# A change to a kernel

A Trainium2 kernel in Tile. Each change is traced through the code before it is run; then its result is given, and at the end why.

## The inputs

From the reference program:

~~~python
D_MODEL = 1024
BATCH = 1
SEQ = 1024
DEPTH = 1
CHUNK = 64
N_META = 16
D_MIX = D_MODEL
D_ATTN = D_MIX // 2
HEAD_DIM = 64
N_HEADS = D_ATTN // HEAD_DIM
D_POOL = D_MIX - D_ATTN
POOL_WINDOWS = (2, 4, 8, 16)
N_POOL_GROUPS = len(POOL_WINDOWS)
POOL_GROUP_DIM = D_POOL // N_POOL_GROUPS
D_IN = 3 * D_ATTN + N_HEADS + D_POOL
D_FF = ((8 * D_MODEL + 3 * 256 - 1) // (3 * 256)) * 256
Q_BLOCK = 128
EPS = 1e-6
kernel_name = "hymba_fox_poolformer_block"
_drawn_inputs = setup_inputs
def setup_inputs(seed: int = 0) -> dict:
    key = jax.random.key(seed)
    ks = jax.random.split(key, 16)
    x = jax.random.normal(ks[0], (BATCH, SEQ, D_MODEL), jnp.float32)
    meta_tokens = jax.random.normal(ks[1], (N_META, D_MODEL), jnp.float32)
    norm1_w = 1.0 + 0.05 * jax.random.normal(ks[2], (DEPTH, D_MODEL), jnp.float32)
    w_in = jax.random.normal(ks[3], (DEPTH, D_MODEL, D_IN), jnp.float32) * D_MODEL ** -0.5
    w_in = w_in.at[:, :, 3 * D_ATTN:3 * D_ATTN + N_HEADS].multiply(0.1)
    b_fgate = 2.0 + 2.0 * jax.random.uniform(ks[4], (DEPTH, N_HEADS), jnp.float32)
    q_norm_w = 1.0 + 0.05 * jax.random.normal(ks[5], (DEPTH, HEAD_DIM), jnp.float32)
    k_norm_w = 1.0 + 0.05 * jax.random.normal(ks[6], (DEPTH, HEAD_DIM), jnp.float32)
    w_pool = jax.random.normal(ks[7], (DEPTH, N_POOL_GROUPS, POOL_GROUP_DIM, POOL_GROUP_DIM),
                               jnp.float32) * POOL_GROUP_DIM ** -0.5
    pool_scale = 1.0 + 0.1 * jax.random.normal(ks[8], (DEPTH, D_POOL), jnp.float32)
    w_out = jax.random.normal(ks[9], (DEPTH, D_MIX, D_MODEL), jnp.float32) * D_MIX ** -0.5
    norm2_w = 1.0 + 0.05 * jax.random.normal(ks[10], (DEPTH, D_MODEL), jnp.float32)
    w_gate = jax.random.normal(ks[11], (DEPTH, D_MODEL, D_FF), jnp.float32) * D_MODEL ** -0.5
    w_up = jax.random.normal(ks[12], (DEPTH, D_MODEL, D_FF), jnp.float32) * D_MODEL ** -0.5
    w_down = jax.random.normal(ks[13], (DEPTH, D_FF, D_MODEL), jnp.float32) * D_FF ** -0.5
    return {"x": x, "meta_tokens": meta_tokens, "norm1_w": norm1_w, "w_in": w_in,
            "b_fgate": b_fgate, "q_norm_w": q_norm_w, "k_norm_w": k_norm_w,
            "w_pool": w_pool, "pool_scale": pool_scale, "w_out": w_out,
            "norm2_w": norm2_w, "w_gate": w_gate, "w_up": w_up, "w_down": w_down}
def setup_inputs(seed=0):
    import zlib
    import numpy as np
    out = dict(_drawn_inputs(seed))
    spreads = {}
    factors = {'q_norm_w': 6.835, 'k_norm_w': 6.639}
    for name, (base, spread) in spreads.items():
        noise = np.random.default_rng([zlib.crc32(name.encode()), seed]).standard_normal(out[name].shape)
        drawn = base * np.exp(spread * noise) if base else spread * noise
        out[name] = __import__('jax').numpy.asarray(drawn.astype(out[name].dtype))
    for name, factor in factors.items():
        out[name] = (out[name] * factor).astype(out[name].dtype)
    return out
~~~

## The kernel

This version passes the check below. Parts that the changes do not touch are left out, as marked.

~~~python
from contextlib import ExitStack
import concourse.bass as bass
import concourse.tile as tile
from concourse import mybir
from concourse._compat import with_exitstack
FT = mybir.dt.float32
FR = mybir.dt.float32r
AF = mybir.ActivationFunctionType
OP = mybir.AluOpType
AX = mybir.AxisListType
D = 1024
KT = D // 128
META = 16
SEQ = 1024
L = META + SEQ
NH = 8
HD = 64
NP = NH // 2
FF = 2816
NF = FF // 128
ST = 9
EPS = 1e-6
BIG = 1e30
CH3 = ((0, 348), (348, 346), (694, 346))
CHQ = ((16, 512), (528, 512))
PRE = 0
VC, VK = 768, 6
RA, LW = 10, 4
NB = (3, 6)
CW, KW, SW, W1 = 2, 2, 3, 3
TL = (2, 3)
NKEEP = 16
LL, LS = 4, 2
LA = 3
MAXN = {0: (2, 0, 0), 1: (0, 2, 2, 2, 2, 2, 2)}
SUBV = 2
MID = 1
AGE = 2
FILL = [0] * 8 + [14 / 40] * 8
@with_exitstack
def block_kernel(ctx, tc, hT, n1w, w_f, w_v, w_u, w_qk, b_f, qnw, knw, w_pool, pscale, w_out, n2w, w_g, w_up, w_d, outT):
    nc = tc.nc
    U = ctx.enter_context(tc.tile_pool(name="U", bufs=1))
    DR = ctx.enter_context(tc.tile_pool(name="DR", bufs=1, space=bass.MemoryType.DRAM))
    PSP = ctx.enter_context(tc.tile_pool(name="PSP", bufs=8, space=bass.MemoryType.PSUM))
    ctx.enter_context(tc.manual_schedule())
    NU, NHS, NAUX = 40, 12, 3
    cnt = [0]
    def nm(s):
        cnt[0] += 1
        return f"{s}_{cnt[0]}"
    def ut(cols, dt=FT, s="u"):
        return U.tile([128, cols], dt, tag="u", bufs=NU, padded_shape=None, name=nm(s))
    def hs(cols, dt=FT, s="h"):
        return U.tile([128, cols], dt, tag="hs", bufs=NHS, name=nm(s))
    def ps(s="ps"):
        return PSP.tile([128, 512], FT, tag="ps", name=nm(s))
    def const(shape, dt, s):
        return U.tile(shape, dt, name=s, bufs=1)
    def f(ap):
        return ap.bitcast(FT)
    mm = nc.tensor.matmul
    V, A, G = nc.vector, nc.scalar, nc.gpsimd
    def table(i):
        A.add_instruction(mybir.InstLoadActFuncSet(name=nc.get_next_instruction_name(), engine=mybir.EngineType.Activation,
                                                   act_func_set_id=i, ins=[], outs=[]))
    onesf = const([128, 128], FT, "onesf")
    G.memset(onesf, 1.0)
    identf = hs(128, FT, "identf")
    G.affine_select(identf, onesf, pattern=[[1, 128]], compare_op=OP.is_equal, fill=0.0, base=0, channel_multiplier=-1)
    ident = const([128, 128], FR, "ident")
    V.tensor_copy(ident, identf)
    ones = const([128, 128], FR, "ones")
    V.tensor_copy(ones, onesf)
    tri = const([128, 128], FT, "tri")
    G.affine_select(tri, onesf, pattern=[[1, 128]], compare_op=OP.is_ge, fill=0.0, base=0, channel_multiplier=-1)
    bones = const([128, 128], FR, "bones")
    G.memset(f(bones), 0.0)
    for i in range(2):
        V.tensor_copy(bones[64 * i:64 * i + 64, 64 * i:64 * i + 64], onesf[64 * i:64 * i + 64, 0:64])
    maskA = const([128, 128], FR, "maskA")
    maskf = hs(128, FT, "maskf")
    G.memset(maskf, 0.0)
    G.affine_select(maskf, maskf, pattern=[[1, 128]], compare_op=OP.is_ge, fill=-BIG, base=0, channel_multiplier=-1)
    V.tensor_copy(maskA, maskf)
    maskB = const([128, 512], FT, "maskB")
    G.memset(maskB, 0.0)
    G.affine_select(maskB[:, 384:], maskB[:, 384:], pattern=[[-1, 128]], compare_op=OP.is_ge, fill=-BIG, base=0, channel_multiplier=1)
    sel = const([16, 8], FT, "sel")
    V.tensor_copy(sel, onesf[:16, :8])
    G.affine_select(sel, sel, pattern=[[1, 8]], compare_op=OP.is_equal, fill=0.0, base=0, channel_multiplier=-1)
    sel2 = hs(8, FT, "sel2")
    G.affine_select(sel2[:16], onesf[:16, :8], pattern=[[1, 8]], compare_op=OP.is_equal, fill=0.0, base=8, channel_multiplier=-1)
    V.tensor_add(sel, sel, sel2[:16])
    n1 = const([128, KT], FT, "n1")
    n2 = const([128, KT], FT, "n2")
    qw = const([128, 1], FT, "qw")
    kw = const([128, 1], FT, "kw")
    psc = const([128, 4], FT, "psc")
    bfg = const([128, NH], FT, "bfg")
    nc.sync.dma_start(n1, n1w)
    def split_w(stage, cols, mk, he, le):
        h, l = mk(cols, FR, "wh"), mk(cols, FR, "wl")
        if he is A:
            A.activation(h, stage, AF.Copy)
        else:
            he.tensor_copy(h, stage)
        le.tensor_tensor(l, stage, f(h), op=OP.subtract)
        return h, l
    def load(src, cols, mk, eng=None):
        t = mk(cols, FT, "wst")
        (eng or nc.sync).dma_start(t, src)
        return t
    def aux(cols, dt=FT, s="ax"):
        return U.tile([128, cols], dt, tag="aux", bufs=NAUX, name=nm(s))
    def rsqrt_newton(g, t, tmp, e1=None):
        (e1 or V).tensor_tensor(tmp, t, g, op=OP.mult)
        V.scalar_tensor_tensor(tmp, tmp, -0.5, g, op0=OP.mult, op1=OP.mult)
        V.scalar_tensor_tensor(g, tmp, 1.5, g, op0=OP.add, op1=OP.mult)
    table(6)
    xh, xl = [], []
    sqacc = None
    wfs = const([128, KT, 16], FR, "wfs")
    fg_ps = [ps("fg") for _ in CH3]
    k0_ps = [ps("k0") for _ in CH3]
    wv = []
    def prep_v(i):
        s = load(w_v[:, 2 * i:2 * i + 2, :].rearrange("p k f -> p (k f)"), 1024, aux)
        h, l = ut(1024, FR, "wh"), ut(1024, FR, "wl")
        A.activation(h[:, :VC], s[:, :VC], AF.Copy)
        if VC < 1024:
            V.tensor_copy(h[:, VC:], s[:, VC:])
        V.tensor_tensor(l, s, f(h), op=OP.subtract)
        wv.append((h, l))
    wk0s = aux(1024, FT, "wk0s")
    wk0 = w_qk[1].rearrange("p k f -> p (k f)")
    wk0h, wk0l = ut(1024, FR, "wh"), ut(1024, FR, "wl")
    def wk0_split(W):
        A.activation(wk0h[:, W], wk0s[:, W], AF.Copy)
        V.tensor_tensor(wk0l[:, W], wk0s[:, W], f(wk0h)[:, W], op=OP.subtract)
    A.dma_start(wk0s[:, :128], wk0[:, :128])
    A.dma_start(wk0s[:, 128:], wk0[:, 128:])
    wf = hs(KT * 8, FT, "wf")
    A.dma_start(wf, w_f.rearrange("p k f -> p (k f)"))
    for k in range(KT):
        xs = ut(L, FT, "xs")
        if k == 0:
            for o, n in CH3:
                nc.sync.dma_start(xs[:, o:o + n], hT[:, 0, o:o + n])
        else:
            nc.sync.dma_start(xs, hT[:, k, :])
        if k == 0:
            wk0_split(slice(0, 128))
            wf3 = wf.rearrange("p (k f) -> p k f", k=KT)
        h, l = ut(L, FR, "xh"), ut(L, FR, "xl")
        for o, n in CH3 if k == 0 else [(0, L)]:
            A.activation(h[:, o:o + n], xs[:, o:o + n], AF.Copy, scale=n1[:, k:k + 1])
            V.scalar_tensor_tensor(l[:, o:o + n], xs[:, o:o + n], n1[:, k:k + 1], f(h)[:, o:o + n], op0=OP.mult, op1=OP.subtract)
            if k == 0 and o == 0:
                V.tensor_copy(wfs[:, :, 0:8], wf3)
                V.tensor_tensor(wfs[:, :, 8:16], wf3, f(wfs)[:, :, 0:8], op=OP.subtract)
        xh.append(h)
        xl.append(l)
        if k == 0:
            wk0_split(slice(128, 1024))
            sqacc = ut(L, FT, "sqacc")
            A.activation(sqacc, xs, AF.Square)
        else:
            sq = ut(L, FT, "sq")
            A.activation(sq, xs, AF.Square)
            G.tensor_tensor(sqacc, sqacc, sq, op=OP.add)
        s0, s1 = k == 0, k == KT - 1
        W = slice(128 * k, 128 * k + 128)
# ... lines 174 to 180 left out
        if k == 3:
            for t, src in ((n2, n2w), (psc, pscale), (bfg, bass.AP(tensor=b_f.tensor, offset=b_f.offset, ap=[[0, 128], [1, NH]]))):
                A.dma_start(t, src)
            for t, src in ((qw, qnw), (kw, knw)):
                for i in range(2):
                    A.dma_start(t[64 * i:64 * i + 64], src)
        if k >= VK:
            prep_v(k - VK)
    V.tensor_scalar(kw, kw, 8.0, None, op0=OP.mult)
# ... lines 190 to 192 left out
    for c, (o, n) in enumerate(CH3):
        A.activation(fgT[:16, o:o + n], fg_ps[c][:16, :n], AF.Copy)
    v32 = [ut(1024, FT, "v32") for _ in range(5)]
    rcol = const([128, ST], FT, "rcol")
    def v_mm(j):
        sz = min(128, L - 128 * j)
        T = slice(128 * j, 128 * j + sz)
        p = ps("v")
        for k in range(KT):
            vh, vl = wv[k // 2]
            W = slice(512 * (k % 2), 512 * (k % 2) + 512)
            mm(p[:sz], xh[k][:, T], vh[:, W], start=k == 0, stop=False)
            mm(p[:sz], xh[k][:, T], vl[:, W], start=False, stop=False)
            mm(p[:sz], xl[k][:, T], vh[:, W], start=False, stop=k == KT - 1)
        return p
    def v_evac(j, p):
        sz = min(128, L - 128 * j)
        A.activation(v32[j // 2][:sz, 512 * (j % 2):512 * (j % 2) + 512], p[:sz], AF.Copy, scale=rcol[:sz, j:j + 1])
    vp = v_mm(0)
    acch, accl = split_w(sqacc, L, ut, A, V)
# ... lines 213 to 216 left out
        sz = min(128, L - 128 * j)
# ... lines 218 to 225 left out
    A.activation(rcol, qcol, AF.Ln)
    A.activation(rcol, rcol, AF.Exp, scale=-0.5)
    rsqrt_newton(rcol, qcol, rtmp)
    for c, (o, n) in enumerate(CH3):
# ... lines 230 to 235 left out
    def qk_evac(p, n, cols, w, out):
        h, l, s = hs(n, FR, "sqh"), hs(n, FR, "sql"), hs(n, FT, "sq")
        A.activation(h, p[:, :n], AF.Square)
        A.activation(s, p[:, :n], AF.Square)
        V.tensor_tensor(l, s, f(h), op=OP.subtract)
        def rest():
# ... lines 242 to 246 left out
            A.activation(g, t, AF.Ln)
            A.activation(g, g, AF.Exp, scale=-0.5)
            G.tensor_tensor(s2, t, g, op=OP.mult)
            def last():
                V.scalar_tensor_tensor(s2, s2, -0.5, g, op0=OP.mult, op1=OP.mult)
                V.scalar_tensor_tensor(g, s2, 1.5, g, op0=OP.add, op1=OP.mult)
                V.scalar_tensor_tensor(out, p[:, :n], w, g, op0=OP.mult, op1=OP.mult)
            later.append(last)
        later.append(rest)
    def run_later(now):
        for g in now:
            g()
# ... lines 259 to 266 left out
    KAT = []
    def gates():
# ... lines 269 to 275 left out
        pz3 = pz[:, :72].rearrange("p (j h) -> p j h", h=8)
        V.tensor_tensor(z3[:, 0:8], pz3[:, 0:8], rcol[:, 0:8, None].to_broadcast([128, 8, 8]), op=OP.mult)
        V.tensor_tensor(z3[:16, 8:9], pz3[:16, 8:9], rcol[:16, 8:9, None].to_broadcast([16, 1, 8]), op=OP.mult)
        V.tensor_tensor(z3, z3, bfg[:, None, :].to_broadcast([128, ST, 8]), op=OP.add)
        mn, d = hs(72, FT, "mn"), hs(72, FT, "d")
        V.tensor_scalar(mn, z, 0.0, None, op0=OP.min)
        V.scalar_tensor_tensor(d, mn, 2.0, z, op0=OP.mult, op1=OP.subtract)
        A.activation(d, d, AF.Exp)
        table(5)
        A.activation(d, d, AF.Ln, bias=1.0)
        table(6)
        lf = hs(72, FT, "lf")
        V.tensor_tensor(lf, mn, d, op=OP.subtract)
        yield
        pl, pt = ps("cl"), ps("ct")
        mm(pl[:, :72], tri, lf, start=True, stop=True)
        mm(pt[:, :72], onesf, lf, start=True, stop=True)
        tot, pre = hs(72, FT, "tot"), hs(72, FT, "pre")
        A.activation(tot, pt[:, :72], AF.Copy)
        V.memset(pre[:, 0:8], 0.0)
        for j in range(1, ST):
# ... lines 297 to 299 left out
        c3 = cum.rearrange("p (j h) -> p j h", h=8)
        KAT.append(ut(L, FR, "kat"))
        kaf = hs(32 * ST, FR, "ka")
        ka4 = kaf.rearrange("p (j h e) -> p j h e", h=8, e=4)
        V.tensor_copy(ka4[:, :, :, 2:4], onesf[:, None, 0:16].to_broadcast([128, ST, 16]).rearrange("p j (h e) -> p j h e", e=2))
        V.tensor_scalar(ka4[:, :, :, 0:1], c3[:, :, :, None], -1.0, None, op0=OP.mult)
        V.scalar_tensor_tensor(ka4[:, :, :, 1:2], c3[:, :, :, None], -1.0, f(ka4)[:, :, :, 0:1], op0=OP.mult, op1=OP.subtract)
        yield
        pk = None
        for j in range(ST):
# ... lines 310 to 312 left out
            o = 128 * (j % 4)
            nc.tensor.transpose(pk.bitcast(FR)[:32, o:o + sz], kaf[:sz, 32 * j:32 * j + 32], ident[:sz, :sz])
            if j % 4 == 3 or j == ST - 1:
                A.activation(KAT[0][:32, 512 * (j // 4):512 * (j // 4) + o + sz], pk[:32, :o + sz], AF.Copy)
        yield
    order = [("q", 0)] + [(c, i) for i in range(1, NP - 1) for c in "kq"]
    order += [("u", g) for g in (3, 2, 1, 0)] + [("k", NP - 1), ("q", NP - 1)]
    staged = []
    def load_w(x):
        c, i = order[x]
        return load((w_u[i] if c == "u" else w_qk[2 * i + (c == "k")]).rearrange("p k f -> p (k f)"), 1024, aux)
    gt = gates()
    for j in range(2, ST):
# ... lines 326 to 330 left out
        if j == 2:
            A.activation(rb, qrow, AF.Ln)
            A.activation(rb, rb, AF.Exp, scale=-0.5)
            rtm = ut(L, FT, "rtm")
            rsqrt_newton(rb, qrow, rtm)
# ... lines 336 to 340 left out
    def proj_mm(w, o, n):
        wh, wl = w
        p = ps("pj")
        for k in range(KT):
            W = slice(128 * k, 128 * k + 128)
            mm(p[:, :n], wh[:, W], xh[k][:, o:o + n], start=k == 0, stop=False)
            mm(p[:, :n], wl[:, W], xh[k][:, o:o + n], start=False, stop=False)
            mm(p[:, :n], wh[:, W], xl[k][:, o:o + n], start=False, stop=k == KT - 1)
        return p
    pooled, late_u, psplit = [None] * 4, [], {}
    def pool(g, u):
        src = u
        for i in range(g + 1):
            w = 1 << i
            lo = 2 * w - 1
            dst = ut(L, FT, "uw")
            G.tensor_tensor(dst[:, lo:], src[:, lo:], src[:, lo - w:L - w], op=OP.add)
            src = dst
        pooled[g] = u[:, META:]
        def last():
            V.scalar_tensor_tensor(pooled[g], src[:, META:], 1.0 / (2 << g), pooled[g], op0=OP.mult, op1=OP.subtract)
        late_u.append(last)
    v_evac(ST - 1, vp)
    for x, (c, i) in enumerate(order):
        if x + 2 < len(order):
            staged.append(load_w(x + 2))
        if c == "u":
            t = ut(L, FT, "u")
        else:
            t = ut(L if c == "k" else SEQ, FT, c + "32")
            (k32 if c == "k" else q32)[i] = t
        if x + 1 == len(order):
            now, later[:] = later[:], []
# ... lines 374 to 377 left out
            for k in range(KT):
                W = slice(128 * k, 128 * k + 128)
# ... lines 380 to 393 left out
            break
        for o, n in CHQ if c == "q" else CH3:
            p = proj_mm(wcur, o, n)
            if o < 512 and n + o < 600 and x + 1 < len(order):
                wnext = split_w(staged.pop(0), 1024, ut, A, V)
            now, later[:] = later[:], []
            if o > 512 and late_u:
                late_u.pop(0)()
            if c == "u":
                V.tensor_tensor(t[:, o:o + n], p[:, :n], rb[:, o:o + n], op=OP.mult)
            else:
                a = o - META if c == "q" else o
                qk_evac(p, n, slice(o, o + n), kw if c == "k" else qw, t[:, a:a + n])
            run_later(now)
        if c == "u":
            pool(i, t)
        wcur = wnext
    mixp = [None] * 4
    def pool_map(g):
        ph, pl = psplit[g]
        h, l = ut(SEQ, FR, "mph"), ut(SEQ, FR, "mpl")
        W = slice(128 * g, 128 * g + 128)
        for b in range(2):
            S = slice(512 * b, 512 * b + 512)
            p = ps("pm")
            mm(p, wph[:, W], ph[:, S], start=True, stop=False)
            mm(p, wpl[:, W], ph[:, S], start=False, stop=False)
            mm(p, wph[:, W], pl[:, S], start=False, stop=True)
            A.activation(h[:, S], p, AF.Copy, scale=psc[:, g:g + 1])
            V.scalar_tensor_tensor(l[:, S], p, psc[:, g:g + 1], f(h)[:, S], op0=OP.mult, op1=OP.subtract)
        mixp[g] = (h, l)
    h2 = [None] * KT
    mixa = []
    def out_mm(mix, w, half):
        p = ps("o")
        S = slice(512 * half, 512 * half + 512)
        n = len(mix)
        for k in reversed(range(n)):
            h, l = mix[k]
            W = slice(128 * k, 128 * k + 128)
            mm(p, w[0][:, W], h[:, S], start=k == n - 1, stop=False)
            mm(p, w[1][:, W], h[:, S], start=False, stop=False)
            mm(p, w[0][:, W], l[:, S], start=False, stop=k == 0)
        return p
    fill_q = []
    split_done = []
    jobs = []
    def out_load(x):
        mix_of, ks, m, first = jobs[x]
        n = 128 * sum(k1 - k0 for k0, k1 in ks)
        s, o = (hs if n <= 512 else aux)(n, FT, "wos"), 0
        for k0, k1 in ks:
            nc.sync.dma_start(s[:, o:o + 128 * (k1 - k0)], w_out[m, :, k0:k1, :].rearrange("p k f -> p (k f)"))
            o += 128 * (k1 - k0)
        return s
    def h_load(x):
        if x < len(jobs) and jobs[x][3] and h2[jobs[x][2]] is None:
            h2[jobs[x][2]] = ut(SEQ, FT, "h2")
            nc.sync.dma_start(h2[jobs[x][2]], hT[:, jobs[x][2], META:])
    def out_split(s):
        n = s.shape[1]
        if n > 512:
            return split_w(s, n, aux, A, G)
        t = aux(2 * n, FR, "wo")
        h, l = t[:, :n], t[:, n:]
        A.activation(h, s, AF.Copy)
        G.tensor_tensor(l, s, f(h), op=OP.subtract)
        return h, l
    wo = {}
    def fill(n):
        while n and fill_q and fill_q[0][0] <= len(split_done):
            fill_q.pop(0)[1]()
            n -= 1
    def out_job(x, b, p=None):
        mix_of, ks, m, first = jobs[x]
        if b == 0:
            if x not in wo:
                wo[x] = out_split(out_load(x))
            for y in (x + 1, x + 2):
                if y < len(jobs) and y not in wo:
                    wo[y] = out_load(y)
            h_load(x)
            h_load(x + 1)
        p = out_mm(mix_of(), wo[x], b) if p is None else p
        S = slice(512 * b, 512 * b + 512)
        V.tensor_tensor(h2[m][:, S], p, h2[m][:, S], op=OP.add)
        if b == 1:
            wo.pop(x)
        elif x + 1 < len(jobs):
            wo[x + 1] = out_split(wo[x + 1])
    def out_fill(need, mix_of, ks, ms, first):
        for m in ms:
            x = len(jobs)
            jobs.append((mix_of, ks, m, first))
            fill_q.extend([(need, lambda x=x: out_job(x, 0)), (need, lambda x=x: out_job(x, 1))])
    vhb = []
    for i in range(2):
        vhb.append([ut(192 * nj, FR, "vh").rearrange("p (j c) -> p j c", c=192) for nj in (5, 4)])
        for t, nj in zip(vhb[i], (5, 4)):
            V.tensor_copy(t[:, :, 64:128], onesf[:, None, 0:64].to_broadcast([128, nj, 64]))
    Mc = [const([128, 4, 68], FR, f"Mc{i}") for i in range(2)]
    for t in Mc:
        G.memset(f(t), 0.0)
        V.tensor_copy(t[:, :, 64:66], onesf[:, 0:8].rearrange("p (a e) -> p a e", e=2))
    heads = {}
    SE = V
    def stack(h):
        q, k = q32[h // 2], k32[h // 2]
        dma = nc.sync.dma_start
        T, B = slice(0, 64), slice(64, 128)
        R, O = (T, B) if h % 2 == 0 else (B, T)
        t = []
        def start():
            t.extend([ut(SEQ, FR, "Q1"), ut(SEQ, FR, "Q2"), ut(L, FR, "K1"), ut(L, FR, "K2")])
            dma(f(t[1])[64:66], f(KAT[0])[4 * h + 2:4 * h + 4, :SEQ])
            dma(f(t[3])[64:68], f(KAT[0])[4 * h:4 * h + 4])
        def kc(o, n):
            C = slice(o, o + n)
            A.activation(t[2][R, C], k[R, C], AF.Copy)
            dma(f(t[3])[T, C], f(t[2])[R, C])
            if h % 2:
                dma(f(t[2])[T, C], f(t[2])[B, C])
        def qc(o, n):
            C = slice(o, o + n)
            A.activation(t[0][R, C], q[R, C], AF.Copy)
            dma(f(t[0])[O, C], f(t[0])[R, C])
        def ql(o, n):
            C = slice(o, o + n)
            SE.tensor_tensor(t[1][T, C], q[R, C], f(t[0])[R, C], op=OP.subtract)
        def kl(o, n):
            C = slice(o, o + n)
            SE.tensor_tensor(t[2][B, C], k[R, C], f(t[2])[R, C], op=OP.subtract)
            if o:
                heads[h] = tuple(t)
        bg.extend([start, lambda: kc(0, 520), lambda: kc(520, 520), lambda: qc(0, 512), lambda: qc(512, 512),
                   lambda: ql(0, 512), lambda: kl(0, 520), lambda: ql(512, 512), lambda: kl(520, 520)])
    def vsplit(h):
        for j, a, e in ((0, 0, 2), (2, 0, 2), (4, 0, 1), (5, 1, 2), (6, 0, 2), (8, 0, 1)):
            def piece(j=j, a=a, e=e):
                sz = min(128, L - 128 * j)
                src = v32[j // 2].rearrange("p (a c) -> p a c", c=512)[:sz, a:e, 64 * h:64 * h + 64]
                t, J = vhb[h % 2][j // 5], slice(j % 5, j % 5 + e - a)
                A.activation(t[:sz, J, 0:64], src, AF.Copy)
                G.tensor_tensor(t[:sz, J, 128:192], src, f(t)[:sz, J, 0:64], op=OP.subtract)
            bg.append(piece)
    bg = []
    def background(n):
        while n and bg:
            bg.pop(0)()
            n -= 1
    mparts = {}
    def mx_steps(h, b):
        Q1, Q2, K1, K2 = heads[h]
        mp = U.tile([128, 4, 3], FT, tag="mp", bufs=3, name=nm("mp"))
        mparts[h, b] = mp
        V.memset(mp, -3e38)
        steps = []
        for a in range(4):
            i = 4 * b + a
            T = slice(128 * i, 128 * i + 128)
            Ls = META + 128 * (i + 1)
            nch = -(-Ls // 512)
            sizes = {1: [Ls], 2: [Ls // 2] * 2, 3: [348, 346, 346]}[nch]
            o = 0
            for c, n in enumerate(sizes):
                def step(T=T, o=o, n=n, a=a, c=c, last=c == nch - 1):
                    p = ps("s")
                    mm(p[:, :n], Q1[:, T], K1[:, o:o + n], start=True, stop=False)
                    mm(p[:, :n], Q2[0:66, T], K2[0:66, o:o + n], start=False, stop=True)
                    if last:
                        V.tensor_tensor_reduce(p[:, :n], p[:, :n], maskB[:, 512 - n:], 1.0, -3e38, OP.add, OP.max,
                                               accum_out=mp[:, a, c:c + 1])
                    else:
                        V.tensor_reduce(mp[:, a, c:c + 1], p[:, :n], op=OP.max, axis=AX.X)
                steps.append(step)
                o += n
        return steps
    mcount = [0]
    def mt(h, b):
        Q2 = heads[h][1]
        mc = Mc[mcount[0] % 2]
        mcount[0] += 1
        mx = U.tile([128, 4], FT, tag="mx", bufs=3, name=nm("mx"))
        V.tensor_reduce(mx, mparts[h, b], op=OP.max, axis=AX.X)
        V.tensor_scalar(mc[:, :, 66:67], mx[:, :, None], -1.0, None, op0=OP.mult)
        V.scalar_tensor_tensor(mc[:, :, 67:68], mx[:, :, None], -1.0, f(mc)[:, :, 66:67], op0=OP.mult, op1=OP.subtract)
        def fin():
            p = ps("mt")
            for a in range(4):
                nc.tensor.transpose(p.bitcast(FR)[:68, 128 * a:128 * a + 128], mc[:, a, :], ident)
            A.activation(Q2[64:68, 512 * b:512 * b + 512], p[64:68], AF.Copy)
        return fin
    a32 = {}
    def sp_steps(h, b):
        Q1, Q2, K1, K2 = heads[h]
        vb = vhb[h % 2]
        last_j = 4 if b == 0 else ST - 1
        state = {}
        def cols_of(j):
            lo = 128 * j - META - 512 * b
            return lo, max(lo, 0)
        def front(js, g):
            p = ps("st")
            p32, ph = ut(512, FT, "p32"), hs(512, FR, "ph")
            g["p32"], g["ph"], g["parts"] = p32, ph, []
            o = 0
            for j in js:
                sz = min(128, L - 128 * j)
                lo, c0 = cols_of(j)
                n = 512 - c0
                T, F = slice(128 * j, 128 * j + sz), slice(512 * b + c0, 512 * b + 512)
                x0 = c0 - lo
                nx = min(n, 128 - x0)
                mm(p[:sz, o:o + n], K1[:, T], Q1[:, F], start=True, stop=False)
                if nx > 0:
                    mm(p[:sz, o:o + nx], ident[:sz, :sz], maskA[:sz, x0:x0 + nx], start=False, stop=False)
                mm(p[:sz, o:o + n], K2[:68, T], Q2[:68, F], start=False, stop=True)
                if g["parts"] and g["parts"][-1][0] == sz:
                    g["parts"][-1][2] = o + n
                else:
                    g["parts"].append([sz, o, o + n])
                o += n
            for sz, o0, o1 in g["parts"]:
                A.activation(ph[:sz, o0:o1], p[:sz, o0:o1], AF.Exp)
                A.activation(p32[:sz, o0:o1], p[:sz, o0:o1], AF.Exp)
        def mid(g, sub):
            ph, pl, p32 = g["ph"], hs(512, FR, "pl"), g["p32"]
            g["P"] = ph, pl
            for sz, o0, o1 in g["parts"]:
                sub.tensor_tensor(pl[:sz, o0:o1], p32[:sz, o0:o1], f(ph)[:sz, o0:o1], op=OP.subtract)
        def back(js, g):
            if js[0] == 0:
                state["pv"] = ps("pv")
            pv = state["pv"]
            ph, pl = g["P"]
            o = 0
            for j in js:
                sz = min(128, L - 128 * j)
                lo, c0 = cols_of(j)
                n = 512 - c0
                v = vb[j // 5][:sz, j % 5]
                mm(pv[:, c0:], v[:, 0:128], ph[:sz, o:o + n], start=j == 0, stop=False)
                mm(pv[:64, c0:], v[:, 128:192], ph[:sz, o:o + n], start=False, stop=False)
                mm(pv[:, c0:], v[:, 0:128], pl[:sz, o:o + n], start=False, stop=j == last_j)
                o += n
        N, Dn = slice(0, 64), slice(64, 128)
        def end_a():
            pv = state["pv"]
            r = state["r"] = ut(512, FT, "r")
            A.activation(r[Dn], pv[Dn], AF.Ln)
            A.activation(r[Dn], r[Dn], AF.Exp, scale=-1.0)
        def end_b():
            pv, r = state["pv"], state["r"]
            if h % 2 == 0 and b == 0:
                a32[h // 2] = ut(SEQ, FT, "a32")
            V.tensor_tensor(pv[Dn], pv[Dn], r[Dn], op=OP.mult)
            V.scalar_tensor_tensor(r[N], pv[Dn], 2.0, r[Dn], op0=OP.subtract, op1=OP.mult)
            E = slice(64 * (h % 2), 64 * (h % 2) + 64)
            V.scalar_tensor_tensor(a32[h // 2][E, 512 * b:512 * b + 512], pv[N], -1.0, r[N], op0=OP.mult, op1=OP.mult)
            if h % 2:
                if b == 0:
                    mixa.append((ut(SEQ, FR, "mh"), ut(SEQ, FR, "ml")))
                mh, ml = mixa[h // 2]
                S = slice(512 * b, 512 * b + 512)
                def piece():
                    A.activation(mh[:, S], a32[h // 2][:, S], AF.Copy)
                    (V if h == NH - 1 else G).tensor_tensor(ml[:, S], a32[h // 2][:, S], f(mh)[:, S], op=OP.subtract)
                bg.extend([piece] + [lambda: None] * 6 + [lambda: split_done.append(h)])
        groups = ((0,), (1,), (2, 3, 4)) if b == 0 else ((0,), (1,), (2,), (3,), (4,), (5,), (6, 7, 8))
        out = []
        for x, js in enumerate(groups):
            g = {}
            out.append((lambda js=js, g=g: front(js, g), lambda sub, g=g: mid(g, sub), lambda js=js, g=g: back(js, g),
                        (end_a, end_b) if x == len(groups) - 1 else None))
        return out
    units = [(h, b) for h in range(NH) for b in range(2)]
    out_fill(0, lambda: mixp, ((4, 8),), range(0, 8), True)
    wo0 = out_load(0)
    out_fill(4, lambda: mixa[0:2], ((0, 2),), range(0, 8), False)
    wo[0] = out_split(wo0)
    h_load(0)
    wo[1] = out_load(1)
    for g in (3, 2, 1, 0):
        pool_map(g)
    stack(0)
    for x in range(2):
        fill(1)
        background(3)
        now, later[:] = later[:], []
        run_later(now)
    background(4)
    vsplit(0)
    for _ in range(7):
        fill(1)
        background(2)
    stack(1)
    for s in mx_steps(*units[0]):
        s()
        background(2)
    fin = mt(*units[0])
    fill(2)
    fin()
    acc = [None, None]
    wc = []
    def wc_prep(i):
        s = hs(512, FT, "wos")
        nc.sync.dma_start(s.rearrange("p (m c) -> p m c", m=2), w_out[2 * i:2 * i + 2, :, 2:4, :].rearrange("m p k f -> p m (k f)"))
        t = ut(1024, FR, "wc")
        A.activation(t[:, :512], s, AF.Copy)
        G.tensor_tensor(t[:, 512:], s, f(t)[:, :512], op=OP.subtract)
        for m in range(2):
            wc.append((t[:, 256 * m:256 * m + 256], t[:, 512 + 256 * m:768 + 256 * m]))
    def c_job(m, b):
        p = out_mm(mixa[2:4], wc[m], b)
        S = slice(512 * b, 512 * b + 512)
        V.tensor_tensor(h2[m][:, S], p, h2[m][:, S], op=OP.add)
        sq = hs(512, FT, "sq2")
        A.activation(sq, h2[m][:, S], AF.Square)
        if m == 0:
            acc[b] = sq
        else:
            G.tensor_tensor(acc[b], acc[b], sq, op=OP.add)
    def spill(ms, b):
        for m in ms:
            nc.sync.dma_start(h2d[m][:, 512 * b:512 * b + 512], h2[m][:, 512 * b:512 * b + 512])
    h2d = [DR.tile([128, SEQ], FT, name=f"h2d{m}") for m in range(KT)]
    r2 = [None, None]
    comb = {}
    def norm2(b):
        st = {}
        def n_a():
            st["a"] = split_w(acc[b], 512, hs, A, V)
        def n_b():
            ah, al = st["a"]
            p, st["t"] = ps("n2"), hs(512, FT, "t2")
            mm(p, ones, ah, start=True, stop=False)
            mm(p, ones, al, start=False, stop=True)
            V.tensor_scalar(st["t"], p, 1.0 / D, EPS, op0=OP.mult, op1=OP.add)
        def n_c():
            r2[b] = hs(512, FT, "r2")
            A.activation(r2[b], st["t"], AF.Ln)
            A.activation(r2[b], r2[b], AF.Exp, scale=-0.5)
        def n_d():
            rsqrt_newton(r2[b], st["t"], hs(512, FT, "tm2"))
        return [n_a, n_b, n_c, n_d]
    def x_half(k, b):
        S = slice(512 * b, 512 * b + 512)
        V.scalar_tensor_tensor(h2[k][:, S], h2[k][:, S], n2[:, k:k + 1], r2[b], op0=OP.mult, op1=OP.mult)
    def x_split(name, k, src, e):
        c = ut(1024, FR, "cb")
        comb.setdefault(name, [None] * 4)[k] = c
        A.activation(c[:, :512], src, AF.Copy)
        dl.append((name, lambda: e.tensor_tensor(c[:, 512:], src, f(c)[:, :512], op=OP.subtract)))
    def x_pieces(b):
        def one(k):
            if k < KT:
                x_half(k, b)
            if k:
                x_split(f"B{k // 5 + 1}{b + 1}", (k - 1) % 4, h2[k - 1][:, 512 * b:512 * b + 512], SE2[k - 1])
        return [(("X", b, k - 1), lambda k=k: one(k)) for k in range(KT + 1)]
    pq, dl = [], []
    def work(n):
        while n and (pq or dl):
            now, dl[:] = dl[:], []
            if pq:
                pq.pop(0)[1]()
            for _, g in now:
                g()
            n -= 1
    def need(tag, name):
        while tag and any(t == tag for t, _ in pq):
            work(1)
        for x in [x for x in dl if x[0] == name]:
            x[1]()
            dl.remove(x)
    def norm_pieces(b, n):
        g = norm2(b)
        pq.append((None, g[0]))
        pq.extend([(None, lambda: None)] * n + [(None, x) for x in g[1:]])
    for m in range(KT):
        fill_q.extend([(7, lambda m=m: c_job(m, 0)), (7, lambda: work(1))])
    def first_half():
        spill(range(KT), 0)
        norm_pieces(0, NB[0])
        pq.extend(x_pieces(0))
# ... lines 779 to 782 left out
    def max_next(k):
        while k:
            if not mq:
                if not ahead or ahead[0][0] not in heads:
                    return
                u = ahead.pop(0)
                mq.extend((u, x) for x in mx_steps(*u))
            u, x = mq.pop(0)
            x()
            if not mq:
                fins.append((u, mt(*u), step))
            k -= 1
# ... lines 795 to 798 left out
    def finish(age):
        while fins and fins[0][2] <= step - age:
            u, g, _ = fins.pop(0)
            g()
            ready.add(u)
    behind, mids, ends = [], [], []
    def drain(to):
        while len(behind) > to:
            g, e = behind.pop(0)
            for m in mids:
                m(V)
            mids.clear()
            g()
            if e:
                e[0]()
                ends.append(e[1])
    hidd = [DR.tile([128, SEQ], FT, name=f"hidd{i}") for i in range(NF)]
    NPR = NF // 2
    SEQ7 = (1, 2, 6, 7, 5, 3, 4)
    BOF = {1: "B11", 2: "B21", 3: "B22", 4: "T4", 5: "T1", 6: "T2", 7: "T3"}
# ... lines 819 to 826 left out
    DROP = range(NKEEP, NF - TL[0])
# ... lines 828 to 830 left out
    def d_ahead(x):
        while dnext[0] < len(dseq) and dnext[0] <= x + LL:
            r, ft = dseq[dnext[0]]
            wraw[r, ft] = load(w_d[ft, :, 512 * r:512 * r + 512], 512, hs)
            if r == 0 or ft in DROP:
                hraw[r, ft] = load(hidd[ft], SEQ, aux)
            dnext[0] += 1
        while dnext[1] < len(dseq) and dnext[1] <= x + LS:
            r, ft = dseq[dnext[1]]
            if (r, ft) in hraw:
                hid[ft] = split_w(hraw.pop((r, ft)), SEQ, ut, A, V)
            s, t = wraw.pop((r, ft)), ut(1024, FR, "wd")
            A.activation(t[:, :512], s, AF.Copy)
            G.tensor_tensor(t[:, 512:], s, f(t)[:, :512], op=OP.subtract)
            wd[r, ft] = t
            dnext[1] += 1
    ws, gate, waiting = {}, {}, []
    WE, UE, XE, SE2 = (V, V, G), G, (V, G, V, G), (V,) * 8
    W0E = {11: V, 12: V, 21: V, 22: G}
    def w_raw(i, u):
        src = (w_up if u else w_g)[i].rearrange("p a k f -> p (a k f)")
        d = ws[i, u] = {"raw": [load(src[:, 1024 * a:1024 * a + 1024], 1024, ut) for a in range(2)], "s": {}}
        r = d["raw"]
        d["A"] = {11: r[0][:, :512], 12: r[0][:, 512:], 21: r[1][:, :512], 22: r[1][:, 512:]}
    w0 = {}
    def w0_load():
        for u in range(2):
            w_raw(0, u)
    def w0_prep(u, n):
        t = w0[u, n] = ut(1024, FR, "w0")
        src = ws[0, u]["A"][n]
        A.activation(t[:, :512], src, AF.Copy)
        dl.append((("w0", n), lambda: W0E[n].tensor_tensor(t[:, 512:], src, f(t)[:, :512], op=OP.subtract)))
    def w_prep(x):
        i, u, j = stream[x]
        d = ws[i, u]
        B = d["A"]
        E = WE[x % len(WE)]
# ... lines 869 to 873 left out
        if j == 3:
            G.tensor_tensor(B[12], B[12], B[11], op=OP.subtract)
        src = B[{1: 11, 2: 12, 6: 11, 7: 21, 5: "s1", 3: 12, 4: 22}[j]]
        t = ut(1024, FR, "ws")
        A.activation(t[:, :512], src, AF.Copy)
        E.tensor_tensor(t[:, 512:], src, f(t)[:, :512], op=OP.subtract)
        d["s"][j] = t
    def product(x):
        i, u, j = stream[x]
        w, p = ws[i, u]["s"].pop(j), ps("gu")
        for k in range(4):
            W, Wl = slice(128 * k, 128 * k + 128), slice(512 + 128 * k, 640 + 128 * k)
            c = comb[BOF[j]][k]
            mm(p, w[:, W], c[:, :512], start=k == 0, stop=False)
            mm(p, w[:, Wl], c[:, :512], start=False, stop=False)
            mm(p, w[:, W], c[:, 512:], start=False, stop=k == 3)
        return p
    def block(i, u, a, b, t, p=None):
        if u == 0:
            t = hs(512, FT, "eg") if t is None else t
            A.activation(t, t if p is None else p, AF.Silu)
            gate[i, a, b] = t
            return
        g = gate.pop((i, a, b))
        t = g if t is None else t
        (UE if p is None else V).tensor_tensor(t, t if p is None else p, g, op=OP.mult)
        waiting.append((2 * i + a, b, t))
    def stores():
        for ft, b, t in waiting:
            A.dma_start(hidd[ft][:, 512 * b:512 * b + 512], t)
        waiting.clear()
    def evac(x, p):
        i, u, j = stream[x]
        d = ws[i, u]
        def tt(out, other):
            V.tensor_tensor(out, p, other, op=OP.add)
        if j == 1:
            d["x"] = hs(512, FT, "ex")
            A.activation(d["x"], p, AF.Copy)
        elif j == 2:
            t = hs(512, FT, "e11")
# ... lines 915 to 926 left out
        elif j == 3:
            tt(d["x"], d["x"])
            block(i, u, 0, 1, d["x"])
        else:
            tt(d["u3"], d["u3"])
            block(i, u, 1, 0, d["u3"])
            ws.pop((i, u))
    raws = []
    for e in stream:
        if e[:2] not in raws:
            raws.append(e[:2])
    first = {e: next(x for x, y in enumerate(stream) if y[:2] == e) for e in raws}
    done_prep = [0]
    def w_ahead(x):
        while raws and first[raws[0]] <= x + RA:
            w_raw(*raws.pop(0))
        while done_prep[0] < len(stream) and done_prep[0] <= x + LW:
            w_prep(done_prep[0])
            done_prep[0] += 1
    T2s = []
    def t_pieces():
        lo, hi = slice(0, 512), slice(512, 1024)
        out = []
        def one(k):
            if k < 4:
                a, c = h2[k], h2[k + 4]
                V.tensor_tensor(a[:, lo], a[:, hi], a[:, lo], op=OP.subtract)
                T2s.append(hs(512, FT, "T2"))
                V.tensor_tensor(T2s[k], c[:, hi], a[:, lo], op=OP.subtract)
            if k:
                a, c = h2[k - 1], h2[k + 3]
                x_split("T2", k - 1, T2s[k - 1], V)
                G.tensor_tensor(a[:, hi], c[:, hi], a[:, hi], op=OP.subtract)
                G.tensor_tensor(c[:, lo], c[:, lo], T2s[k - 1], op=OP.subtract)
        for k in range(5):
            out.append(("T2", lambda k=k: one(k)))
        for name, o, S in (("T3", 0, hi), ("T1", 0, lo), ("T4", 4, lo)):
            for k in range(4):
                out.append((name, lambda k=k, o=o, S=S, name=name: x_split(name, k, h2[k + o][:, S], XE[k])))
        return out
    for n, (h, b) in enumerate(units):
        while (h, b) not in ready:
            if any(u == (h, b) for u, _, _ in fins):
                finish(0)
            else:
                max_next(1)
        if b == 0 and 0 < h < NH - 1:
            stack(h + 1)
        if (h, b) == (NH - 1, 0):
            bg.extend([lambda i=i: wc_prep(i) for i in range(4)])
        if (h, b) == (NH - 1, 1):
            bg.append(w0_load)
            pq.extend((None, lambda u=u, n=n: w0_prep(u, n)) for n in (11, 12, 21, 22) for u in range(2))
        if b == 1 and h + 1 < NH:
            background(99)
            vsplit(h + 1)
        for x, (front, mid, back, end) in enumerate(sp_steps(h, b)):
# ... lines 984 to 988 left out
            if len(mids) > MID:
                mids.pop(0)(V if step % SUBV == 0 else G)
            max_next(MAXN[b][x])
            for e in now:
# ... lines 993 to 1020 left out
    for b in range(2):
        banks = [[ps("gu") for a in range(2)] for u in range(2)]
        for k in range(KT):
# ... lines 1024 to 1033 left out
            work(KW)
            if b and k >= W1:
                w_ahead(k - KT)
        for u in range(2):
# ... lines 1038 to 1056 left out
    for r in range(2):
        order, tl = plan[r]
        pb = {(m, b): ps("d") for m in range(4) for b in range(2)}
        def part(fs, m, b):
            S = slice(512 * b, 512 * b + 512)
            for ft in fs:
                (h, l), w = hid[ft], wd[r, ft]
                W, Wl = slice(128 * m, 128 * m + 128), slice(512 + 128 * m, 640 + 128 * m)
                s0, s1 = ft == order[0], ft == order[-1]
                mm(pb[m, b], w[:, W], h[:, S], start=s0, stop=False)
                mm(pb[m, b], w[:, Wl], h[:, S], start=False, stop=False)
                mm(pb[m, b], w[:, W], l[:, S], start=False, stop=s1)
        def leave(ft):
            wd.pop((r, ft))
            if r or ft in DROP:
                hid.pop(ft)
# ... lines 1073 to 1093 left out
def kernel(**inputs):
# ... lines 1095 to 1098 left out
    def cols(w, n):
        return w.reshape(-1, 128, n, 128).transpose(2, 1, 0, 3)
    def pairs(w):
        return w.reshape(2, 4, 128, NF // 2, 2, 128).transpose(3, 2, 4, 0, 1, 5).reshape(NF // 2, 128, 4, 4, 128)
    hT = np.concatenate([a["meta_tokens"], a["x"][0]], axis=0).T.reshape(KT, 128, L).transpose(1, 0, 2)
    w_in = a["w_in"][0]
# ... lines 1105 to 1126 left out
    for name, x in arrays.items():
        x = np.ascontiguousarray(x)
        feed[f"in_{name}"] = x
        args.append(nc.dram_tensor(f"in_{name}", x.shape, mybir.dt.from_np(x.dtype), kind="ExternalInput").ap())
    args.append(nc.dram_tensor("outT", (KT, 128, SEQ), FT, kind="ExternalOutput").ap())
# ... lines 1132 to 1134 left out
    out = r.results[0]["outT"].reshape(D, SEQ)
    return np.ascontiguousarray(out.T)[None]
~~~

## The check

Each version is built for the chip and then run in the instruction-level simulator with its race detector on. The run must end, and the outputs must be finite and agree with the reference within bounds. A version can fail by a data race, a semaphore race, a deadlock, NaN or inf, wrong values, a read of memory that it has not written, or a refusal by the build. The simulator fills memory that was never written with NaN and refuses most reads of bytes that still belong to an earlier tile. Tile gives a tile its slot at its first write; tiles of one tag take their slots in the order in which the code first writes them, while other ready work may be reordered; a deadlock over slots is found when the kernel is built.

## Change 1, to the kernel above

~~~diff
--- before.py
+++ after.py
@@ -44,7 +44,7 @@
     DR = ctx.enter_context(tc.tile_pool(name="DR", bufs=1, space=bass.MemoryType.DRAM))
     PSP = ctx.enter_context(tc.tile_pool(name="PSP", bufs=8, space=bass.MemoryType.PSUM))
     ctx.enter_context(tc.manual_schedule())
-    NU, NHS, NAUX = 40, 12, 3
+    NU, NHS, NAUX = 38, 16, 3
     cnt = [0]
     def nm(s):
         cnt[0] += 1
~~~

### Trace

1. The single hunk changes `NU, NHS, NAUX = 40, 12, 3` to `38, 16, 3`. Tag "u" (`ut`) drops from 40 to 38 slots, tag "hs" rises from 12 to 16, and "aux" stays at 3. No instruction, shape, index, semaphore or PSUM bank is edited.

2. Space. The widest "u" tile is L = 1040 fp32 columns, or 4160 B, so two fewer slots give back 8320 B. The widest printed "hs" tile is 512 columns, or 2048 B, so four more cost 8192 B. The pool shrinks by 128 B. The allocator has no new reason to refuse.

3. More "hs" slots. Extra slots only loosen the waits on that tag. Nothing indexes a slot by number: `mparts`, `acc` and `r2` hold tile objects. That side closes.

4. Question: does any point in program order need more than 38 live "u" tiles? A slot comes back only after the tile's last access, so a first write placed before every possible release cannot proceed. Two dense places need counting: the u/k/q projections and the start of attention.

5. Projections, x = 8 ("u", 0), o = 0. Live tiles:
   - xh and xl: 16
   - v32: 5
   - KAT: 1
   - k32[0..2] and q32[0..2]: 6
   - u tiles of groups 3, 2, 1: 3
   - the last `uw` of pool(1), held until `if o > 512 and late_u`: 1
   - wcur: 2
   - wnext: 2

   That is 36, and `t` makes 37. The allocations of `rb` and `qrow` are in lines left out; if both are "u" tiles, the total is 39. This place stays undecided.

6. Start of attention. Before `stack(1)`, `fill(1)` runs 2 + 7 = 9 times. Every early entry has need 0, so each call runs one half job: (0,0), (0,1), (1,0), ... (3,1), (4,0). Job (4,0) calls `h_load(x)` and `h_load(x + 1)`, so h2[0] to h2[5] are loaded: 6 tiles. They live on, since later jobs and `c_job` add into them.

7. The other live "u" tiles at that point:
   - mixp: 4 pairs = 8. Each is read by `out_mm(mix_of(), ...)` of jobs 0 to 7, and jobs 5 to 7 have not begun.
   - vhb: 2 × 2 = 4, already written with ones.
   - v32: 5, read by `vsplit(1)` and later heads.
   - KAT: 1, read by every `start`.
   - k32 and q32: 8. Index 0 is still needed by `stack(1)`, since h // 2 = 0; indices 1 to 3 by later heads. The allocation of k32[0] is not printed; without it there are 7.
   - Q1, Q2, K1, K2 of head 0: 4, read by `mx_steps` and `sp_steps`.

   The sum is 8 + 4 + 5 + 1 + 8 + 4 = 30, and with six h2 it is 36.

8. Is head 0's background finished by then? `stack(0)` queues 9 pieces and the calls take 3 + 3 + 4, so yes. `vsplit(0)` queues 6 and seven `background(2)` calls clear them. `stack(1)` then queues 9 more.

9. `mx_steps(0, 0)` has Ls = 144, 272, 400, 528, giving 1 + 1 + 1 + 2 = 5 steps, each followed by `background(2)`: up to 10 pieces, enough for all 9. The first step's two pieces are `start` and `kc(0, 520)`. `start` writes Q2 and K2 by DMA, giving 37 and 38. `kc` then writes K1 by `A.activation(t[2][R, C], ...)`, which needs a 39th slot, and `qc` needs a 40th for Q1. The old value, 40, fits exactly.

10. Can a tile be released before K1's write? k32[0] and q32[0] are last read by `kl` and `ql` of this same stack, which read K1 and Q1. The mixp tiles need jobs 5 to 7, whose weights pass `out_split`, with its `A.activation(h, s, AF.Copy)` written later on ScalarE, whose order `tc.manual_schedule()` keeps as written. Head 0's tiles and v32 are read by phases after it, and h2[6], h2[7] are later first writes of the same tag. No release can precede the blocked write.

11. If the unseen k32[0] were in another tag, Q1 would still be the 39th tile, with 38 slots and the same absent releases. The finding holds either way.

12. Weighing: space and "hs" are safe. The projection phase may already exceed 38, on unseen lines; the attention start does so on printed lines on any schedule. The forecast is a cyclic wait over "u" slots, found when the kernel is built.

Verdict before the run: it deadlocks (chance of passing: 3 in 100).

### Result

The version deadlocked.

~~~text
DeadlockException: Deadlock detected!
Tile K1_388_2237 (needed by I-2241, InstActivation from kernel.py::512) is waiting for a slot of tag 'u' of pool 'U' (bufs=38); all of that tag's slots are held by K1_354_2035, K2_355_2036, K2_389_2238, Q1_352_2033, Q2_353_2034, Q2_387_2236, h2_330_1952, h2_349_2014, h2_366_2093, h2_371_2136, h2_376_2175, h2_381_2210, k32_140_865, k32_188_1099, k32_277_1710, k32_73_440, kat_110_642, mph_332_1956, mph_336_1970, mph_340_1984, mph_344_1998, mpl_333_1957, mpl_337_1971, mpl_341_1985, mpl_345_1999, q32_124_777, q32_168_1004, q32_216_1238, q32_300_1832, v32_59_362, v32_60_363, v32_61_364, v32_62_365, [cut]
If the tiles on a line above must be live at the same time, raise bufs= for their tag or give some of them another tag.
  line 1132, in kernel: with tile.TileContext(nc) as tc:
~~~

## Trying a fix

Steps 9 and 10 found it: K1_388_2237 is the 39th tile against `bufs=38`, and Q1 makes 40. The holder list is cut. A repair must supply two places; `v32[4]` uses only 512 columns, so "hs" can hold it, and a smaller shift, 39 and 14, supplies the other.

~~~diff
--- before.py
+++ after.py
@@ -45,5 +45,5 @@
     PSP = ctx.enter_context(tc.tile_pool(name="PSP", bufs=8, space=bass.MemoryType.PSUM))
     ctx.enter_context(tc.manual_schedule())
-    NU, NHS, NAUX = 38, 16, 3
+    NU, NHS, NAUX = 39, 14, 3
     cnt = [0]
     def nm(s):
@@ -193,5 +193,5 @@
     for c, (o, n) in enumerate(CH3):
         A.activation(fgT[:16, o:o + n], fg_ps[c][:16, :n], AF.Copy)
-    v32 = [ut(1024, FT, "v32") for _ in range(5)]
+    v32 = [ut(1024, FT, "v32") for _ in range(4)] + [hs(512, FT, "v32")]
     rcol = const([128, ST], FT, "rcol")
     def v_mm(j):
~~~

Attention start now needs 39 "u" tiles and has 39. Index 4 of `v32` serves only j = 8, columns 0 to 511, so its accesses fit. "hs" keeps 13 slots beside it, above the old 12. Space is 64 B below the passing kernel. The risk is the feed-forward phase, where `v32` is dead and "u" has one slot fewer; lookahead there can mostly wait, but some of its lines are left out. Chance of passing: 70 in 100.

The patched version passed the check.

The patched version passed the check; it was not run on a chip. The patch cures the fault: a 39th "u" slot and `v32[4]` in "hs" supply both places. No run tested either hunk alone. It gives up half of the change, one of two "u" slots returned and two of four "hs" slots dropped, and one "hs" slot holds `v32[4]` until head 7's `vsplit`. That feed-forward lookahead "can mostly wait" was a guess at left-out lines.

## Why change 1 failed

The rule that decides the case comes from Tile's behaviour and the message: a tile takes its slot at its first write and, when every slot of its tag is held, gets one only after a holder's last access. If every holder's last access comes only after the blocked write, the build cannot proceed; raising the count or moving a tile to another tag can cure it, and so can an order in which a holder is released earlier. Before the change, the "u" tag had just enough slots for both of head 1's remaining first writes, so neither had to wait for a release.

On a chip. The build stops while the instructions are being ordered, so no program exists and nothing reaches a chip.

The trace in hindsight. The forecast was right. Step 10 is false in one detail: job (4, 0) has already run `wo[x + 1] = out_split(wo[x + 1])`, so job 5's weights are split before the blocked write, and only jobs 6 and 7 have that activation after it. Every mixp tile is still read by jobs 6 and 7, and job 5's matmuls are also issued later, so its conclusion stands. Steps 6, 7 and 9 decided it.

The result settles the doubt in step 7: `k32_73_440` shows that k32[0] holds a "u" slot, so the variant of step 11 did not arise. Step 5's possible earlier overflow rested on left-out lines. The build ordered the instructions past the projections, so 38 slots sufficed there. Step 2's space sum is not contradicted, though it rests on the printed widths.

To carry over. When a change lowers a tag's `bufs`, count the tiles live at the densest point in program order, including those written by DMA, and check that some holder's last access can come without waiting for the first write beyond the count.
